# A change to a kernel

A Trainium2 kernel in raw Bass. Each change is traced through the code before it is run; then its result is given, and at the end why.

## The inputs

From the reference program:

~~~python
D_MODEL = 1024
BATCH = 1
SEQ = 1024
DEPTH = 1
EXPAND = 2
D_INNER = EXPAND * D_MODEL
D_CONV = D_INNER // 2
D_RET = D_INNER - D_CONV
RET_HEADS = 4
RET_QK_DIM = 256
RET_V_DIM = D_RET // RET_HEADS
CONV_WIDTH = 31
CHUNK = 128
ROPE_BASE = 10000.0
NORM_EPS = 1e-6
N_IN = 3 * D_CONV + 2 * RET_HEADS * RET_QK_DIM + 2 * D_RET
_first_inputs = first_inputs
_narrow_inputs = first_inputs
CHUNK_2 = 64
D_MIX = D_MODEL
HEAD_DIM = 64
GROUP_W = D_MIX // 4
A_GROUPS = GROUP_W // HEAD_DIM
A_BLOCK = 128
B_HEADS = GROUP_W // HEAD_DIM
B_PREV_CHUNKS = 8
B_BAND = (B_PREV_CHUNKS + 1) * CHUNK_2
REL_CLIP = 128
C_HEADS = GROUP_W // HEAD_DIM
IDX_HEADS = 8
IDX_DIM = 64
TOPK_MAX = 256
Q_BLOCK = 128
T5_BUCKETS = 32
T5_MAX_DIST = 128
N_MEM = 256
M_HEADS = GROUP_W // HEAD_DIM
DEEPNORM_ALPHA = (2 * DEPTH) ** 0.25
DEEPNORM_BETA = (8 * DEPTH) ** -0.25
LN_EPS = 1e-5
D_IN = sum(SPLITS)
_first_inputs_2 = second_inputs
_narrow_inputs_2 = second_inputs
CHUNK_3 = 64
D_FF = 2816
def setup_inputs(seed=0):
    out = dict(first_inputs(seed))
    for name, value in second_inputs(seed + 1).items():
        if name != "x":
            out[name + "_2"] = value
    for name, value in third_inputs(seed + 2).items():
        if name != "x":
            out[name + "_3"] = value
    return out
def setup_inputs(seed=0):
    import zlib
    import numpy as np
    out = dict(_drawn_inputs(seed))
    spreads = {}
    factors = {}
    for name, (base, spread) in spreads.items():
        noise = np.random.default_rng([zlib.crc32(name.encode()), seed]).standard_normal(out[name].shape)
        drawn = base * np.exp(spread * noise) if base else spread * noise
        out[name] = __import__('jax').numpy.asarray(drawn.astype(out[name].dtype))
    for name, factor in factors.items():
        out[name] = (out[name] * factor).astype(out[name].dtype)
    return out
~~~

## The kernel

This version passes the check below. Parts that the changes do not touch are left out, as marked.

~~~python
from contextlib import ExitStack
import numpy as np
import concourse.bass as bass
from concourse import mybir
F32 = mybir.dt.float32
F32R = mybir.dt.float32r
I32 = mybir.dt.int32
ACT = mybir.ActivationFunctionType
ALU = mybir.AluOpType
AXX = mybir.AxisListType.X
P = 128
S = 1024
D = 1024
KT = D // P
TT = S // P
HALF = 512
# ... lines 17 to 26 left out
FT = D_FF // P
# ... lines 28 to 32 left out
COL = {}
# ... lines 34 to 56 left out
def build(nc, a, out):
# ... lines 58 to 70 left out
    with top:
# ... lines 72 to 143 left out
        def open_scalar(act):
# ... lines 145 to 153 left out
            def modulated(k):
                j, i = divmod(k, 2)
# ... lines 156 to 466 left out
        def first_scalar(act):
# ... lines 468 to 473 left out
            for n in range(N_JOBS):
# ... lines 475 to 485 left out
                elif n < V0:
                    i, s = divmod(n - GLU, 2)
# ... lines 488 to 819 left out
        def ret_vector(dve):
# ... lines 821 to 870 left out
            for j in range(KT):
# ... lines 872 to 877 left out
                if j == KT - 3:
                    out_lows(dve, 2)
# ... lines 880 to 1014 left out
                        at_tile(act, t)
                if hT is not None:
                    evacuate(act, TT - 1)
            def run_vector(dve):
                chain = Count(dve, own)
                if split:
                    for j in range(len(late)):
                        high, low, source = part(j)
                        dve.wait_ge(part_hi, j + 1)
                        nc.vector.tensor_tensor(low, source, high.bitcast(F32), ALU.subtract).then_inc(part_lo, 1)
                dve.wait_ge(vec_in, 16 * len(vecs))
                def low_part(t):
                    dve.wait_ge(tr_ok, t + 1)
                    nc.vector.tensor_tensor(hT[1][:, :, t * P:(t + 1) * P],
                                            flat(pair[2]).rearrange("p (k s) -> p k s", s=P),
                                            hT[0][:, :, t * P:(t + 1) * P].bitcast(F32),
                                            ALU.subtract).then_inc(lo_ok, 1)
                for t in range(TT):
                    x_ = xt[:, t % ring, :]
                    y_ = flat(pair[t % 2])
                    dve.wait_ge(out_mm, t + 1)
                    dve.wait_ge(res_in[t % ring], 16 * (t // ring + 1))
                    if first_norm:
                        if t:
                            dve.wait_ge(rms_sq, t)
                        chain.then(nc.vector.tensor_tensor(tmp[:], y_, first_norm[0][:], ALU.mult))
                        nc.vector.tensor_tensor(x_, x_, tmp[:], ALU.add).then_inc(res_ok, 1)
                        dve.wait_ge(norm_sd, 2 * t + 1)
                        chain.then(nc.vector.reciprocal(rr, sd))
                        chain.then(nc.vector.scalar_tensor_tensor(x_, x_, rr, first_norm[1][:], ALU.mult, ALU.mult))
                    else:
                        nc.vector.scalar_tensor_tensor(x_, x_, alpha, y_, ALU.mult, ALU.add).then_inc(res_ok, 1)
                        dve.wait_ge(res_ok, t + 1)
                        if bias:
                            chain.then(nc.vector.tensor_tensor(x_, x_, bias[0][:], ALU.add))
                    for h in range(2):
                        chain.mark(nc.vector.bn_stats(st[:, 6 * h:6 * h + 6], x_[:, h * HALF:(h + 1) * HALF]))
                    chain.settle()
                    nc.vector.bn_aggr(mv_, st).then_inc(norm_in, 1)
                    dve.wait_ge(norm_in, t + 1)
                    chain.then(nc.vector.scalar_tensor_tensor(x_, x_, mv_[:, 0:1], g_bc[:], ALU.subtract, ALU.mult))
                    dve.wait_ge(norm_sd, n_norms * (t + 1))
                    chain.then(nc.vector.reciprocal(rv, sd))
                    nc.vector.scalar_tensor_tensor(x_, x_, rv, b_bc[:], ALU.mult, ALU.add).then_inc(h_ok, 1)
                    if t and parts and t <= raw_from:
                        low_part(t - 1)
                if parts and raw_from == TT:
                    low_part(TT - 1)
            return run_sync, run_tensor, run_scalar, run_vector, out_mm, h_out, raw_ok
        def first_parts(pool, early, own, raw_w, w_parts, raw_x, x_parts, x_ready):
            chain = Count(pool, own)
            ones = ones_col[:].broadcast_to([P, D])
            for i, (raw, (high, low)) in enumerate(zip(raw_w + [raw_x], w_parts + [x_parts])):
                if i in (0, len(raw_w)):
                    pool.wait_ge(*(x_ready if i else early))
                chain.then(nc.gpsimd.tensor_tensor(high, raw, ones[:, 0:raw.shape[1]], ALU.mult))
                nc.gpsimd.tensor_tensor(low, raw, high.bitcast(F32), ALU.subtract)
        h2_parts = (at(52, "h2_hi", [P, KT, S], F32R), at(20, "h2_lo", [P, KT, S], F32R))
        h2 = nc.dram_tensor("h2", (S, D), F32, kind="Internal").ap()
        fg_bc = at(157, "fg_bc", [P, D])
        lg_bc = at(161, "lg_bc", [P, D])
        lb_bc = at(165, "lb_bc", [P, D])
        xo = [at(kb, f"xo{i}", [P, D]) for i, kb in enumerate((169, 173, 177))]
        junk1 = at(117, "junk1", [P, D])
        tmp1 = at(121, "tmp1", [P, D])
        small1 = at(205, "small1", [P, 64])
        yr_parts = (at(125, "yr_hi", [P, KT, S], F32R), at(20, "yr_lo", [P, KT, S], F32R))
        yc_parts = (at(52, "yc_hi", [P, KT, S], F32R), at(85, "yc_lo", [P, KT, S], F32R))
        wo_raw = at(181, "wo_raw", [P, 2, D])
        wo_parts = (at(189, "wo_hi", [P, 2, D], F32R), at(197, "wo_lo", [P, 2, D], F32R))
        ch_w = [sem(f"ch_w{s}") for s in range(3)]
        ch_hi, ch_lo, ch_mm, ch_out, h2_lo_ok = (sem(x) for x in ("ch_hi", "ch_lo", "ch_mm", "ch_out", "h2_lo_ok"))
        wo_in = [sem(f"wo_in{s}") for s in range(2)]
        res_in = [sem(f"res_in{s}") for s in range(3)]
        h2_out = [sem(f"h2_out{s}") for s in range(3)]
        set_ok, vec_in, x_hi_ok, wo_hi_ok, x_lo_ok, wo_lo_ok, wo_used = (sem("o1_" + x) for x in (
            "set", "vec", "xhi", "whi", "xlo", "wlo", "used"))
        o1_mm, gate_ok, res_ok, sq_done, rms_ok, rr_ok, rms_x, bn_ok, bnv_ok, sd_ok, cent_ok2, rv_ok, h_ok, tr_mm, tr_ok = (
            sem("o1_" + x) for x in ("mm", "gate", "res", "sq", "rms", "rr", "rmsx", "bn", "var", "sd", "cent", "rv",
                                     "h", "tr", "trok"))
# ... lines 1095 to 1101 stand in the diff
        mv1 = small1[:, 51:57].rearrange("p (t s) -> p t s", s=2)
        def x_parts(k):
# ... lines 1104 to 1110 stand in the diff
                                        wo_parts[0][:, n % 2, :].bitcast(F32), ALU.subtract).then_inc(wo_lo_ok, 1)
                if n < NK:
                    x = x_parts(k)
                    dve.wait_ge(x_hi_ok, n + 1)
                    nc.vector.tensor_tensor(x[1][:, k % KT, :], (ycT if k < KT else yrT)[:, k % KT, :],
                                            x[0][:, k % KT, :].bitcast(F32), ALU.subtract).then_inc(x_lo_ok, 1)
            at_low[0] = max(at_low[0], min(upto, N_STEPS))
        def out_sync(sp):
            def weights(n):
                if n >= 2:
                    sp.wait_ge(wo_lo_ok, n - 1)
                sp.dma_start(wo_raw[:, n % 2, :], a["w_out"][:, K_ORDER[n % NK], :]).then_inc(wo_in[n % 2], 16)
            def residual(t):
                sp.dma_start(xo[t % 3][:], a["x"][t * P:(t + 1) * P, :]).then_inc(res_in[t % 3], 16)
            def store(t):
                sp.wait_ge(h_ok, t + 1)
                sp.dma_start(h2[t * P:(t + 1) * P, :], xo[t % 3][:]).then_inc(h2_out[t % 3], 16)
            sp.wait_ge(gated, TT)
            sp.wait_ge(ot_mm, TT)
            for n in range(4):
                weights(n)
            sp.wait_ge(pw_mm, KT)
            sp.wait_ge(pw_out, KT)
            for to, src in ((lg_bc, a["ln_in_g"]), (lb_bc, a["ln_in_b"]), (fg_bc, a["final_g"])):
# ... lines 1135 to 1143 stand in the diff
                    store(3 * (g - 1) + i - 11)
                if g and i in (13, 14, 15):
                    t = 3 * (g - 1) + i - 13
                    sp.wait_ge(h2_out[t % 3], 16 * (t // 3 + 1))
                    sp.wait_ge(tr_mm, t + 1)
                    if t + 3 < TT:
                        residual(t + 3)
            sp.wait_ge(o1_mm, TT)
            channel_weights(sp, 2)
            sp.wait_ge(res_ok, TT)
            sp.dma_start(b_row[:], bcast(a["b_row2"], 0, N_R2)).then_inc(b_in, 16)
            sp.wait_ge(sq_done, TT)
            sp.dma_start(w_row[1][1][:], a["w_row2"][:, :, NR0:N_R2]).then_inc(wr_in, 16)
            store(6)
            store(7)
            for t in (5, 6, 7):
                sp.wait_ge(h2_out[t % 3], 16 * (t // 3 + 1))
        def tr_bank(t, b):
            return pair[1][:, b, :] if t < TT - 1 else pair[CH_PAIR[1 + b]][:, 1, :]
        def out_tensor(pe):
            def transposes(t):
                pe.wait_ge(h_ok, t + 1)
                if t and t < TT - 1:
                    pe.wait_ge(h2_lo_ok, t)
                for k in range(KT):
                    last = nc.tensor.transpose(tr_bank(t, k // 4)[:, k % 4 * P:(k % 4 + 1) * P],
                                               xo[t % 3][:, k * P:(k + 1) * P], ident[:])
# ... lines 1171 to 1180 stand in the diff
                    if g and i == 0:
                        pe.wait_ge(gate_ok, 3 * (g - 1) + j + 1)
                    if n == 0 and j == 0:
                        pe.wait_ge(ot_ok, KT * TT)
                    if n == 0 and j == 1:
                        pe.wait_ge(pw_out, KT - 1)
# ... lines 1187 to 1193 stand in the diff
                    pe.wait_ge(o1_mm, O_GROUPS[g][-1] + 1)
                    pe.sem_inc(wo_used, 1)
                else:
                    last.then_inc(wo_used, 1)
            for n in range(3):
                if n == 1:
                    pe.wait_ge(gate_ok, 7)
                if n == 2:
                    pe.wait_ge(gate_ok, 8)
                channel(pe, n, 0)
            for t in O_GROUPS[-1]:
                transposes(t)
            pe.wait_ge(tr_ok, TT)
            bank, w_hi, w_lo = pair[CH_PAIR[0]][:, 1, :], ch_hi_of(0), ch_part_lo[0]
            for k in range(KT):
                nc.tensor.matmul(bank, w_hi[:, k, :], h2_parts[0][:, k, HALF:], start=(k == 0), stop=False)
                nc.tensor.matmul(bank, w_lo[:, k, :], h2_parts[0][:, k, HALF:], start=False, stop=False)
            pe.wait_ge(h2_lo_ok, TT)
            for k in range(KT):
                last = nc.tensor.matmul(bank, w_hi[:, k, :], h2_parts[1][:, k, HALF:], start=False, stop=(k == KT - 1))
            last.then_inc(ch_mm, 1)
            for n in range(1, 3):
                channel(pe, n, 1)
# ... lines 1217 to 1223 stand in the diff
                        act.wait_ge(pw_mm, KT)
# ... lines 1225 to 1236 stand in the diff
                    nc.scalar.activation(h2_parts[0][:, :, t * P:(t + 1) * P],
                                         flat(pair[1]).rearrange("p (k s) -> p k s", s=P), ACT.Copy).then_inc(tr_ok, 1)
                    return
                for b in range(2):
                    last = nc.scalar.activation(h2_parts[0][:, 4 * b:4 * b + 4, t * P:(t + 1) * P],
                                                tr_bank(t, b).rearrange("p (k s) -> p k s", s=P), ACT.Copy)
# ... lines 1243 to 1249 stand in the diff
                    channel_high(act, 1)
                for j, t in enumerate(tokens):
                    act.wait_ge(res_ok, t + 1)
                    if t:
                        act.wait_ge(sq_done, t)
                    nc.scalar.activation(junk1[:], xo[j][:], ACT.Square,
                                         accum_out=ssq[:, j:j + 1]).then_inc(sq_done, 1)
                    if j == 1:
                        highs(at0 + 3)
                act.wait_ge(sq_done, tokens[-1] + 1)
                nc.scalar.activation(sd1, ssq, ACT.Sqrt, bias=eps6[:], scale=1.0 / D).then_inc(rms_ok, 1)
                highs(at0 + 6)
                if g == 2:
                    channel_high(act, 2)
                act.wait_ge(bnv_ok, tokens[-1] + 1)
                nc.scalar.activation(sd2, mv1[:, :, 1], ACT.Sqrt, bias=eps5[:]).then_inc(sd_ok, 1)
                for j, t in enumerate(tokens):
                    highs(at0 + 12 + j)
                    evacuate(t)
                if g == 1:
                    act.wait_ge(h2_out[2], 32)
                    channel_high(act, 0)
        def out_vector(dve):
            def add(j, t):
                dve.wait_ge(o1_mm, t + 1)
                dve.wait_ge(res_in[j], 16 * (t // 3 + 1))
                if t:
                    dve.wait_ge(res_ok, t)
                nc.vector.tensor_tensor(tmp1[:], flat(bank_of[j]), gate_bc[:], ALU.mult).then_inc(gate_ok, 1)
                dve.wait_ge(gate_ok, t + 1)
                nc.vector.tensor_tensor(xo[j][:], xo[j][:], tmp1[:], ALU.add).then_inc(res_ok, 1)
            def normalize(j, t):
                nc.vector.scalar_tensor_tensor(xo[j][:], xo[j][:], rr1[:, j:j + 1], fg_bc[:], ALU.mult,
                                               ALU.mult).then_inc(rms_x, 1)
                dve.wait_ge(rms_x, t + 1)
                for h in range(2):
                    nc.vector.bn_stats(st1[:, j, 6 * h:6 * h + 6], xo[j][:, h * HALF:(h + 1) * HALF]).then_inc(bn_ok, 1)
                dve.wait_ge(bn_ok, 2 * (t + 1))
                nc.vector.bn_aggr(mv1[:, j, :], st1[:, j, :]).then_inc(bnv_ok, 1)
            def center(j, t):
                dve.wait_ge(bnv_ok, t + 1)
                nc.vector.scalar_tensor_tensor(xo[j][:], xo[j][:], mv1[:, j, 0:1], lg_bc[:], ALU.subtract,
                                               ALU.mult).then_inc(cent_ok2, 1)
            def finish(j, t):
                dve.wait_ge(cent_ok2, t + 1)
                nc.vector.scalar_tensor_tensor(xo[j][:], xo[j][:], rv1[:, j:j + 1], lb_bc[:], ALU.mult,
                                               ALU.add).then_inc(h_ok, 1)
            def low_part(t):
                dve.wait_ge(tr_ok, t + 1)
                if t < TT - 1:
                    nc.vector.tensor_tensor(h2_parts[1][:, :, t * P:(t + 1) * P],
                                            flat(pair[1]).rearrange("p (k s) -> p k s", s=P),
                                            h2_parts[0][:, :, t * P:(t + 1) * P].bitcast(F32),
                                            ALU.subtract).then_inc(h2_lo_ok, 1)
                    return
                for b in range(2):
                    last = nc.vector.tensor_tensor(h2_parts[1][:, 4 * b:4 * b + 4, t * P:(t + 1) * P],
                                                   tr_bank(t, b).rearrange("p (k s) -> p k s", s=P),
                                                   h2_parts[0][:, 4 * b:4 * b + 4, t * P:(t + 1) * P].bitcast(F32),
                                                   ALU.subtract)
                last.then_inc(h2_lo_ok, 1)
            nc.vector.memset(small1[:], 1.0).then_inc(set_ok, 1)
# ... lines 1312 to 1323 stand in the diff
                    add(j + 1, t)
                out_lows(dve, at0 + 3)
                dve.wait_ge(rms_ok, g + 1)
                nc.vector.reciprocal(rr1, sd1).then_inc(rr_ok, 1)
                dve.wait_ge(rr_ok, g + 1)
                if g == 0:
                    dve.wait_ge(vec_in, 48)
                for j, t in enumerate(tokens):
                    normalize(j, t)
                    out_lows(dve, at0 + 4 + j)
                for j, t in enumerate(tokens):
                    center(j, t)
                    if j == 1:
                        out_lows(dve, at0 + 7)
                dve.wait_ge(sd_ok, g + 1)
                nc.vector.reciprocal(rv1, sd2).then_inc(rv_ok, 1)
                dve.wait_ge(rv_ok, g + 1)
                for j, t in enumerate(tokens):
                    finish(j, t)
                    out_lows(dve, at0 + 8 + j)
            for t in O_GROUPS[-1]:
                low_part(t)
        row2 = at(148, "row2", [P, TT, N_R2])
        kmT = at(172.25, "kmT", [P, 2, MEM])
        vm = at(174.25, "vm", [P, 2, MEM])
        b_row = at(16, "b_row", [P, N_R2])
        tie = at(16, "tie", [P, S])
        counted = at(13, "counted", [P, 2, S], mybir.dt.uint8)
        iws = at(205, "iws", [P, TT, 8])
        small3 = at(205.25, "small3", [P, 80])
        top_i = at(15.5, "top_i", [P, 3, 6], I32)
        top_f = at(15.625, "top_f", [P, 2, 6])
        def chan(name, i=0):
            return T2[name][0] + i
        def chan_at(o):
            if chan("iq") <= o < chan("mq"):
                return 84 + 4 * (o - chan("iq"))
            return 100 if o == chan("ik") else 20 + 4 * (o - chan("mq")) if o >= chan("mq") else 84 + 4 * o
        chT = [at(chan_at(o), f"ch{o}", [P, S]) for o in range(25)]
        relu = at(104, "relu", [P, 2, S])
        mem_sb = at(84, "mem_sb", [P, 2, D])
        memT = at(92, "memT", [P, KT, MEM])
        w_km = at(100, "w_km", [P, 2, D])
        w_vm = at(108, "w_vm", [P, KT, MEM])
        NR0 = 384
        def row_buffers(n):
            width = N_R2 - NR0 if n else NR0
            return (at(116 + KT * width / 256, f"row_hi{n}", [P, KT, width], F32R),
                    at(116, f"row_raw{n}", [P, KT, width]), at(116, f"row_lo{n}", [P, KT, width], F32R))
        w_row = [row_buffers(n) for n in range(2)]
        SC_AT = {t: sum((u + 1) * P for u in range(2, t)) for t in range(2, TT)}
        choice = at(184.5, "choice", [P, sum((u + 1) * P for u in range(2, TT))])
        ch_raw = [wt[:, 0, :, :], wt[:, 1, :, :], at(201, "ch_raw", [P, KT, P])[:]]
        ch_part_lo = [at(kb, f"ch_lo{i}", [P, KT, P], F32R) for i, kb in enumerate((5, 9, 201))]
        ch_part_hi = [at(kb, f"ch_hi{i}", [P, KT, P], F32R) for i, kb in enumerate((177, 104, 108, 176.5, 180.5))]
        mem_in, kv_mm, kv_ok, memT_mm, memT_ok = (sem("mem_in"), sem("kv_mm"), sem("kv_ok"), sem("memT_mm"),
                                                  sem("memT_ok"))
        b_in, wr_in, row_hi, row_lo, row_mm, row_ok, bq_ok, iws_ok = (sem(x) for x in (
            "b_in", "wr_in", "row_hi", "row_lo", "row_mm", "row_ok", "bq_ok", "iws_ok"))
        lg_mm, relu_ok, acc_ok = sem("lg_mm"), sem("relu_ok"), sem("acc_ok")
        corner_set, counts_ok, step_ok, cand_ok, thr_ok, tie_step = (sem("top_" + x) for x in (
            "corner", "counts", "step", "cand", "thr", "tie"))
        QB = [chan("bq"), chan("bq", 1), chan("cq"), chan("cq", 1), chan("mq"), chan("mq", 1)] + \
            [chan("iq", i) for i in range(4)]
        logits = [(t, g) for t in range(2, TT) for g in range(8)]
        groups = [("iq", 4, ACT.Identity, 0.125), ("ik", 1, ACT.Identity, 1.0), ("cg", 2, ACT.Silu, 1.0),
                  ("a_u", 2, ACT.Gelu_apprx_tanh, 1.0), ("a_g", 2, ACT.Silu, 1.0), ("bq", 2, ACT.Identity, 0.125),
                  ("bk", 2, ACT.Identity, 1.0), ("bg", 2, ACT.Silu, 1.0), ("cq", 2, ACT.Identity, 0.125),
                  ("ck", 2, ACT.Identity, 1.0), ("mq", 2, ACT.Identity, 0.125), ("mg", 2, ACT.Silu, 1.0)]
        channels = [(chan(name, i), func, scale) for name, count, func, scale in groups for i in range(count)]
        N_TIES, TIES_AHEAD = 6 * (TT - 2), 36
        N_CH, LATE, FILL = len(channels), 21, (5, 6)
        SGU_AT = 19
        CH_PAIR = [2, 0, 3, 1, 2, 3, 3] + [n % 4 for n in range(7, SGU_AT)] + [2, 3, 0, 1, 2, 3]
        mixedT = at(52, "mixedT", [P, KT, S])
        wsT = at(136, "wsT", [P, HEADS, P])
        a_row = at(138, "a_row", [1, HEADS * P])
        a_g_bc = at(132, "a_g_bc", [P, MEM])
        a_b_bc = at(133, "a_b_bc", [P, MEM])
        a_in, a_gelu, a_sd, a_mv, a_v_ok, a_mm, a_own, ws_ok, a_mul, a_mixed = (sem(x) for x in (
# ... lines 1404 to 1419 left out
        def channel_step(pe, n, i):
            h, k = divmod(i, KT)
# ... lines 1422 to 1609 left out
        def mix_vector(dve):
# ... lines 1611 to 1650 left out
            def count(n, t, least, op):
                w, at0 = (t + 1) * P, 6 * n + t - 2
                if at0 >= 2:
                    dve.wait_ge(counts_ok, at0 - 1)
# ... lines 1655 to 1756 left out
        def row_values(name):
            at0 = R2[name][0]
            return lambda kt, h: row2[:, kt, at0 + h * 64:at0 + (h + 1) * 64]
# ... lines 1760 to 1901 left out
        def attend_vector(dve):
# ... lines 1903 to 1928 left out
            def reciprocals(n):
# ... lines 1930 to 1932 left out
                at0 = n % 4 * 2
                nc.vector.reciprocal(rsum[:, at0:at0 + 2], sums[:, at0:at0 + 2]).then_inc(inv_sums, 1)
                dve.wait_ge(inv_sums, n + 1)
                nc.vector.tensor_copy(sums_rep[:, n % 2, :, :], rsum[:, at0:at0 + 2].rearrange(
# ... lines 1937 to 2057 left out
        def upto(n, which):
# ... lines 2059 to 2092 left out
        N_SCORES, N_LV = upto(N_ITEM3, is_score), upto(N_ITEM3, has_mm)
        I_ORDER = [4, 5, 6, 7, 2, 3, 0, 1]
        with nc.Block() as block:
# ... lines 2096 to 2108 left out
            def _(pool):
# ... lines 2110 to 2113 left out
                def keys_decayed(n):
# ... lines 2115 to 2120 left out
                    pool.wait_ge(exp_ok, upto(n, has_exp))
# ... lines 2122 to 2138 left out
            def _(pe):
                def level(n):
# ... lines 2141 to 2144 left out
                    if upto(n - 2, is_score):
                        pe.wait_ge(merged, upto(n - 2, is_score))
                    ends = upto(n - 2, lambda x: x == "end")
# ... lines 2148 to 2151 left out
                    else:
                        pe.wait_ge(ke_ok, upto(n, has_diff))
                    if is_level(kind):
                        pe.wait_ge(qe_ok, upto(n, by_q))
# ... lines 2156 to 2167 left out
                def tile_step(w, i):
                    h, k = divmod(i, KT)
# ... lines 2170 to 2251 left out
            def _(act):
# ... lines 2253 to 2259 left out
                def exponents(n):
                    h, kind = items[n]
                    e = dec_e[:, n % N_DEC, :]
                    if has_diff(kind):
                        act.wait_ge(diff_ok, upto(n, has_diff))
                        nc.scalar.activation(e, e, ACT.Abs).then_inc(abs_ok, 1)
                        act.wait_ge(abs_ok, upto(n, has_diff))
                        nc.scalar.activation(e, e, ACT.Exp, scale=-1.0).then_inc(exp_ok, 1)
                    elif kind == "start":
# ... lines 2269 to 2272 left out
                        act.wait_ge(lv_mm, upto(n - N_DEC, has_mm))
                        nc.scalar.activation(e, b, ACT.Exp).then_inc(exp_ok, 1)
                def rows(n):
                    act.wait_ge(lv_mm, upto(n, has_mm))
                    act.wait_ge(el_ok, head_of(n) + 1)
                    act.wait_ge(exp_ok, upto(n + 1, has_exp))
# ... lines 2279 to 2323 left out
            def _(dve):
# ... lines 2325 to 2355 left out
                def forget(h):
# ... lines 2357 to 2361 left out
                    if h >= 2:
                        dve.wait_ge(lv_mm, upto((h - 1) * len(kinds) - 1, has_mm))
# ... lines 2364 to 2374 left out
                def difference(n):
# ... lines 2376 to 2382 left out
                    if upto(n - N_DEC, has_mm):
                        dve.wait_ge(lv_mm, upto(n - N_DEC, has_mm))
                    nc.vector.tensor_tensor(e, b, b[:, :, m - 1:m].broadcast_to([P, S // size, size]),
                                            ALU.subtract).then_inc(diff_ok, 1)
                def queries_decayed(n):
# ... lines 2388 to 2394 left out
                    dve.wait_ge(exp_ok, upto(n, has_exp))
                    if upto(n - N_QE, has_mm):
                        dve.wait_ge(lv_mm, upto(n - N_QE, has_mm))
                    nc.vector.tensor_tensor(to, q, e, ALU.mult).then_inc(qe_ok, 1)
                def merge(n):
# ... lines 2400 to 2402 left out
                    dve.wait_ge(lv_mm, upto(n, has_mm))
                    if upto(n, is_score) > 1:
                        dve.wait_ge(merged, upto(n, is_score) - 1)
# ... lines 2406 to 2525 left out
        def tile_cols(tile, tap):
            at0 = COL["conv_w_3"][0] + tap * 2 * FT + tile
            return cols[:, at0:at0 + 1]
        def bias_col(tile):
            at0 = COL["conv_b_3"][0] + tile
            return cols[:, at0:at0 + 1]
# ... lines 2532 to 3321 left out
    cut = np.cumsum([0, 256, 256, 256, 256, 256, 256, 256, 256, 256, 256, 256, 512, 64, 8, 256, 256])
# ... lines 3323 to 3377 left out
~~~

## The check

Each version is built for the chip and then run in the instruction-level simulator with its race detector on. The run must end, and the outputs must be finite and agree with the reference within bounds. A version can fail by a data race, a semaphore race, a deadlock, NaN or inf, wrong values, a read of memory that it has not written, or a refusal by the build. The simulator fills memory that was never written with NaN and refuses most reads of bytes that still belong to an earlier tile. The race detector takes semaphore waits and drains, with what follows from them, as order. Queue order serves between TensorE's matmuls and transposes, except in the row-tile case below; on another engine it does not order a compute instruction's write after an earlier compute instruction's read, whatever the distance. It also counts as data races, when nothing orders them, two engines on one PSUM bank and 32-partition quadrant, reads included; two matmuls from different row tiles of one tiling mode into one bank and quadrant; and two Pool instructions in which different Q7 cores both read or both write the same 16 partitions, the cores being counted from each operand's start partition. A wait on an engine's compute instruction covers its earlier compute instructions. Most reads of SBUF or PSUM bytes last written under another tensor's name are refused, padding included.

## Change 1, to the kernel above

~~~diff
--- before.py
+++ after.py
@@ -1095,7 +1095,10 @@
         NK = 2 * KT
         K_ORDER = list(range(KT, NK)) + list(range(KT))
         O_GROUPS = [(0, 1, 2), (3, 4, 5), (6, 7)]
-        N_STEPS = len(O_GROUPS) * NK
+        N_STEPS, NEW = len(O_GROUPS) * NK, NK - 2
+        N_SPLITS = N_STEPS - 2 * (len(O_GROUPS) - 1)
+        def steps_until_free(s):
+            return s + 2 * (s // NEW) + 1
         bank_of = (pair[0], pair[3], pair[2])
         ssq, sd1, rr1, sd2, rv1 = (small1[:, 3 * i:3 * i + 3] for i in range(5))
         st1 = small1[:, 15:51].rearrange("p (t s) -> p t s", s=12)
@@ -1104,7 +1107,7 @@
             return yc_parts if k < KT else yr_parts
         at_low = [0]
         def out_lows(dve, upto):
-            for n in range(at_low[0], min(upto, N_STEPS)):
+            for n in range(at_low[0], min(upto, N_SPLITS)):
                 k = K_ORDER[n % NK]
                 dve.wait_ge(wo_hi_ok, n + 1)
                 nc.vector.tensor_tensor(wo_parts[1][:, n % 2, :], wo_raw[:, n % 2, :],
@@ -1135,9 +1138,9 @@
                 sp.dma_start(to[:], bcast(src, 0, D)).then_inc(vec_in, 16)
             for t in range(3):
                 residual(t)
-            for n in range(4, N_STEPS):
+            for n in range(4, N_SPLITS):
                 weights(n)
-                g, i = divmod(n, NK)
+                g, i = (n - 2) // NEW, (n - 2) % NEW + 2
                 if g == 0 and i == 4:
                     first_tiles(sp, a["w_ch2"], T2["iq"][0], ch_w)
                 if g and i in (11, 12, 13):
@@ -1171,10 +1174,11 @@
                 last.then_inc(tr_mm, 1)
             for n in range(N_STEPS):
                 g, i = divmod(n, NK)
-                k = K_ORDER[i]
+                s = n - 2 * g
+                k = K_ORDER[s % NK]
                 if g and i in (10, 11, 12):
                     transposes(3 * (g - 1) + i - 10)
-                pe.wait_ge(wo_lo_ok, n + 1)
+                pe.wait_ge(wo_lo_ok, s + 1)
                 if g == 0:
                     pe.wait_ge(x_lo_ok, i + 1)
                 for j, t in enumerate(O_GROUPS[g]):
@@ -1187,7 +1191,7 @@
                     for h in range(2):
                         last = products(bank_of[j][:, h, :],
                                         [x[:, k % KT, t * P:(t + 1) * P] for x in x_parts(k)],
-                                        [w[:, n % 2, h * HALF:(h + 1) * HALF] for w in wo_parts], i, NK)
+                                        [w[:, s % 2, h * HALF:(h + 1) * HALF] for w in wo_parts], i, NK)
                     if i == NK - 1:
                         last.then_inc(o1_mm, 1)
                 if i == NK - 1:
@@ -1217,7 +1221,7 @@
         def out_scalar(act):
             at_high = [0]
             def highs(upto):
-                for n in range(at_high[0], min(upto, N_STEPS)):
+                for n in range(at_high[0], min(upto, N_SPLITS)):
                     k = K_ORDER[n % NK]
                     act.wait_ge(wo_in[n % 2], 16 * (n // 2 + 1))
                     if n == 2:
@@ -1225,12 +1229,12 @@
                     if n == KT:
                         act.wait_ge(pw_out, KT)
                     if n >= 2:
-                        act.wait_ge(wo_used, n - 1)
+                        act.wait_ge(wo_used, steps_until_free(n - 2))
                     nc.scalar.activation(wo_parts[0][:, n % 2, :], wo_raw[:, n % 2, :], ACT.Copy).then_inc(wo_hi_ok, 1)
                     if n < NK:
                         nc.scalar.activation(x_parts(k)[0][:, k % KT, :], (ycT if k < KT else yrT)[:, k % KT, :],
                                              ACT.Copy).then_inc(x_hi_ok, 1)
-                at_high[0] = max(at_high[0], min(upto, N_STEPS))
+                at_high[0] = max(at_high[0], min(upto, N_SPLITS))
             def evacuate(t):
                 act.wait_ge(tr_mm, t + 1)
                 if t < TT - 1:
@@ -1243,7 +1247,7 @@
                 last.then_inc(tr_ok, 1)
             act.wait_ge(gated, TT)
             for g, tokens in enumerate(O_GROUPS):
-                at0 = NK * (g + 1)
+                at0 = NEW * (g + 1)
                 highs(at0 + 2)
                 if g == 2:
                     act.wait_ge(o1_mm, TT)
@@ -1312,12 +1316,12 @@
             dve.wait_ge(set_ok, 1)
             dve.wait_ge(pw_out, KT)
             for g, tokens in enumerate(O_GROUPS):
-                at0 = NK * (g + 1)
+                at0 = NEW * (g + 1)
                 if g:
                     for j, t in enumerate(O_GROUPS[g - 1]):
-                        out_lows(dve, NK * g + 12 + j)
+                        out_lows(dve, NEW * g + 12 + j)
                         low_part(t)
-                out_lows(dve, at0 + 1)
+                out_lows(dve, at0 + 2)
                 add(0, tokens[0])
                 out_lows(dve, at0 + 2)
                 for j, t in enumerate(tokens[1:]):
~~~

### Trace

1. The hunks in order.
 - Constants: NK = 16, N_STEPS = 48, NEW = 14, N_SPLITS = 44, plus `steps_until_free`.
 - `out_lows`: bound becomes 44 (`wo_parts[1]`, `wo_raw`, `wo_lo_ok`).
 - `out_sync`: 44 loads, with new `g, i` for stores and residuals.
 - `out_tensor`: `s = n - 2 * g` picks k, the `wo_lo_ok` wait and the slot.
 - `highs`: bound 44, and a new `wo_used` threshold.
 - `out_scalar` and `out_vector`: `at0` and the low offsets count in units of 14; the first `out_lows` of a group goes from +1 to +2.

2. Does each token group still sum all sixteen k blocks? Group 0 has n = 0..15 and s = 0..15. Group 1 has n = 16..31 and s = 14..29, so s%16 is 14, 15, 0..13. Group 2 has n = 32..47 and s = 28..43, so s%16 is 12..15, 0..11. Each is a permutation of the sixteen. Load and x block both use `K_ORDER[.. % NK]` of the same split number, so weight and activation match. `products(..., i, NK)` still receives i, so the accumulation position runs 0..15. Only the float32 summing order differs.

3. Do steps 16 and 17 find their old weights intact? They use s = 14 (slot 0) and s = 15 (slot 1). The next writer of slot 0 is split 16, which waits `steps_until_free(14)` = 14 + 2 + 1 = 17. `wo_used` gets one increment per step, so 17 means step 16 is done. Split 17 waits 18, which is step 17. Further values: split 15 waits sf(13) = 14 (step 13); split 29 waits sf(27) = 30 (step 29, s = 27); split 30 waits sf(28) = 33 (step 32, the second use of 28); split 43 waits sf(41) = 46 (step 45, s = 41). Every threshold is the last use.

4. The low half: `out_lows` waits `wo_hi_ok, n + 1`, and that copy had waited for `wo_used`, so the low slot is free as well. PE waits `wo_lo_ok, s + 1`: 15 at step 16, 17 at step 18, 44 at step 47. That covers both halves, since each low follows its high. Raw slots: `weights(n)` waits `wo_lo_ok, n - 1`, meaning low n-2 has read the raw slot, after its high did. No unordered access.

5. Is there a cycle at the first group boundary? DVE does `out_lows(dve, at0 + 2)` = 16, and ACT's opening `highs` is also 16, needing at most step 13. Step 15 needs low 16, which is available, so `o1_mm` reaches 3. `add` for tokens 0, 1, 2 then runs; the second `out_lows(at0 + 2)` is empty. Step 16 waits `gate_ok` 1, 2, 3, all supplied by those adds without ACT. ACT reaches `highs(at0 + 3)` = 17 after the second square and waits `wo_used` 17, which follows the third gate. DVE's `out_lows(17)` comes after all three adds. Under the old +1 offset, low 15 would come only after the first add, which itself waits on step 15; the +2 is what prevents that.

6. Rest of group 0's normalization. ACT posts `rms_ok` before `highs(20)`; DVE waits `rms_ok` before lows 18, 19, 20. Low 21 needs `highs(26)`, which ACT reaches after `bnv_ok` 3 and after posting `sd_ok`; DVE has already done all three `normalize` calls. Finishes interleave with lows 22, 23, 24. Split 25's high waits for step 25, s = 23, low 24, which is posted after the last finish. It closes.

7. The transposes in group 1. PE at n = 26 (i = 10) does `transposes(0)` after step 25. ACT `highs(26)` needs step 25, then evacuates token 0. DVE `out_lows(26)` then `low_part(0)` gives `h2_lo_ok` 1. Step 26 needs low 25, step 27 (after `transposes(1)`) low 26. ACT's `highs(27)` waits sf(24) = 27, that is step 26, which precedes `transposes(1)` on PE. `highs(28)` waits step 27, before `transposes(2)`. No cycle.

8. Sync mapping: n = 4 gives (0, 4), 15 gives (0, 15), 16 gives (1, 2), 29 gives (1, 15), 30 gives (2, 2), 43 gives (2, 15). So i is the step at which the split is first used, and no i in 11..15 is skipped. At n = 25 `weights(25)` needs low 24, then `store(0)` needs `h_ok` 1, already earlier on DVE. At n = 27 it waits `tr_mm` 1, at 28 `tr_mm` 2, at 29 `tr_mm` 3. `transposes(2)` precedes step 28, whose predecessors need only low 27; loads 0..29 are issued by then. Residuals 3, 4, 5 follow.

9. Last group. Store 3, 4, 5 sit at n = 39, 40, 41; `transposes(3..5)` at n = 42..44. ACT runs highs 40, 41, 42, then waits `h2_out[2]` 32 (`store(5)`, sync n = 41, needing low 40 and `h_ok` 6). That store precedes sync's `tr_mm` 4 wait. Then `highs(44)` covers splits 42 and 43 after step 45, whose s = 41 needs only low 42. DVE's `out_lows(44)` precedes `add(0, 6)`, which waits on step 47. The body of `channel_high` is left out; its place relative to the steps keeps the same shift of two splits per group.

10. Do shared bytes suffer? `h2_hi` lies on `yc_hi` and `h2_lo` on `yr_lo`, all [P, KT, S], so token t's h2 columns replace token t's x columns. They are written only after `tr_mm` for t, when its group is finished, in any k order. Later buffers over the weight slots, such as `ch_raw` at 201, come after `o1_mm` TT. PSUM banks are unchanged. All x parts are covered by `x_lo_ok` 16 in group 0.

11. Can a semaphore be met by the wrong increments? `wo_used` has one PE increment per step; the group's last one is a `sem_inc` after waiting for `o1_mm`. That avoids the hazard in the Trainium skill's PSUM page, where a sequencer increment is no completion signal. Skipping values 15 and 16 on ACT does no harm.

12. Weighing: the riskiest new access is the write of split 16 over slot 0 while step 16 rereads split 14; `act.wait_ge(wo_used, steps_until_free(n - 2))` closes it at 17. The boundary deadlock is closed by `out_lows(dve, at0 + 2)` before the first add. No fault is left in the printed lines; the forecast is a pass.

Verdict before the run: it passes the check (chance of passing: 91 in 100).

### Result

The version passed the check. It also gave the right result on a Trainium2 chip.

## Why change 1 passed

A near version deadlocked:

~~~text
DeadlockException: Deadlock detected!
simulate(): machine quiescent with 19 timeline(s) still parked — deadlock:
  core 0 I-11690: parked on SemWait { wait: SyncWait { sync_type: semaphore, id: 183, ant_name: Some("o1_mm"), wait_mode: sem_ge_imm, wait_value: Some(1), wait_reg: None }, receive_overhead_ns: 11 }
  core 0 I-13940: parked on SemWait { wait: SyncWait { sync_type: semaphore, id: 163, ant_name: Some("ch_hi"), wait_mode: sem_ge_imm, wait_value: Some(1), wait_reg: None }, receive_overhead_ns: 35 }
[cut]
~~~

From that version to this one:

~~~diff
--- before.py
+++ after.py
@@ -1322,5 +1322,5 @@
                         out_lows(dve, NEW * g + 12 + j)
                         low_part(t)
-                out_lows(dve, at0 + 1)
+                out_lows(dve, at0 + 2)
                 add(0, tokens[0])
                 out_lows(dve, at0 + 2)
~~~

The easiest break is the first group boundary. PE waits `pe.wait_ge(wo_lo_ok, s + 1)`, so step 15 (s = 15) needs `wo_lo_ok` 16. In group 0 only step 15's last matmuls increment `o1_mm`, and `add(0, tokens[0])` waits for `o1_mm` 1 on the queue that issues the low splits. All sixteen lows must therefore stand before that add. Here `at0 = NEW * (g + 1)` is 14, and `out_lows(dve, at0 + 2)` issues lows up to count 16.

The near version has `at0 + 1` = 15 there. Its remaining low, in the `out_lows(dve, at0 + 2)` that follows, is queued behind the add: DVE waits for PE and PE for DVE. The message shows I-11690 parked on `o1_mm` with `wait_value: Some(1)`, likely that add; the wait on `ch_hi` 1 is likely downstream. In the kernel before the change the same `+ 1` was safe, because `NK * (g + 1) + 1` = 17 covered all sixteen lows.

Rereading is kept safe by `steps_until_free`: split 16 waits for 17 uses, past step 16's second use of split 14. The deciding rule comes from the code: an in-order queue must not wait for a result that needs its own later instruction.

The trace in hindsight. Step 5 decided it: it named the boundary cycle and the `+ 2` that prevents it, and the near version's message bears that out. The sums in steps 2, 3, 4, 7, 8 and 9 recount correctly, among them 17, 33 and 46 for `steps_until_free`. Step 9 rested partly on the omitted `channel_high` body, saying its place "keeps the same shift of two splits per group"; the result settles that doubt, and the pass on the chip agrees.

To carry over. When a change shortens the production count per group, recompute each hand-placed production offset and check that everything the group's last consumer step needs is issued before the producer's queue waits for that step. Also check that a reused slot's release threshold counts its last use.
